# A change to a kernel

A Trainium2 kernel in raw Bass. Each change is traced through the code before it is run; then its result is given, and at the end why.

## The inputs

From the reference program:

~~~python
D_MODEL = 1024
BATCH = 1
SEQ = 256
DEPTH = 2
CHUNK = 64
N_MIXERS = 3
ALPHA = (2.0 * DEPTH) ** 0.25
BETA = (8.0 * DEPTH) ** -0.25
LN_EPS = 1e-5
RMS_EPS = 1e-6
SC_WIDTH = 3
MLA_HEADS = 8
QK_NOPE = 128
QK_ROPE = 64
V_HEAD = 128
Q_LORA = 3 * D_MODEL // 8
KV_LORA = D_MODEL // 4
ROPE_THETA = 10000.0
Q_BLOCK = 128
CONF_WIDTH = 31
D_FF = 4 * D_MODEL
N_A = len(range(0, DEPTH, N_MIXERS))
N_B = len(range(1, DEPTH, N_MIXERS))
N_C = len(range(2, DEPTH, N_MIXERS))
DEPTH_2 = 1
LEFT_CHUNKS = 8
BAND = LEFT_CHUNKS + 1
EPS = 1e-5
D_FF_2 = 2816
SSD_HEADS = 16
SSD_HEAD_DIM = 64
SSD_INNER = SSD_HEADS * SSD_HEAD_DIM
SSD_GROUPS = 2
SSD_STATE = 128
CONV_WIDTH = 4
CONV_DIM = SSD_INNER + 2 * SSD_GROUPS * SSD_STATE
ATT_HEADS = 8
ATT_HEAD_DIM = 64
ATT_INNER = ATT_HEADS * ATT_HEAD_DIM
MAX_REL = 256
MIX_WIDTH = SSD_INNER + ATT_INNER
PROJ_DIM = SSD_INNER + CONV_DIM + SSD_HEADS + 3 * ATT_INNER
_drawn_inputs = setup_inputs
def setup_inputs(seed=0):
    out = dict(first_inputs(seed))
    for name, value in second_inputs(seed + 1).items():
        if name != "x":
            out[name + "_2"] = value
    return out
def setup_inputs(seed=0):
    import zlib
    import numpy as np
    out = dict(_drawn_inputs(seed))
    spreads = {}
    factors = {'mla_g_q': 8.0,
     'mla_g_kv': 8.0,
     'ffn1_norm_2': 5.394,
     'mix_norm_2': 2.936,
     'conv_b_2': 15.315,
     'ssd_norm_2': 27.529,
     'rel_bias_2': 26.563,
     'ffn2_norm_2': 23.028,
     'final_norm_2': 22.773,
     'd_skip_2': 46.108}
    for name, (base, spread) in spreads.items():
        noise = np.random.default_rng([zlib.crc32(name.encode()), seed]).standard_normal(out[name].shape)
        drawn = base * np.exp(spread * noise) if base else spread * noise
        out[name] = __import__('jax').numpy.asarray(drawn.astype(out[name].dtype))
    for name, factor in factors.items():
        out[name] = (out[name] * factor).astype(out[name].dtype)
    return out
~~~

## The kernel

This version passes the check below. Parts that the changes do not touch are left out, as marked.

~~~python
from contextlib import ExitStack
import numpy as np
import concourse.bass as bass
from concourse import mybir
F32 = mybir.dt.float32
F32R = mybir.dt.float32r
BF16 = mybir.dt.bfloat16
ACT = mybir.ActivationFunctionType
ALU = mybir.AluOpType
AX_X = mybir.AxisListType.X
P = 128
TOKENS = 256
# ... lines 13 to 15 left out
HALF = 512
# ... lines 17 to 28 left out
HEADS = 8
NOPE, ROPE, Q_LORA, KV_LORA = 128, 64, 384, 256
# ... lines 31 to 36 left out
ATT_INNER = HEADS * ATT_HD
# ... lines 38 to 50 left out
def shape_constants():
# ... lines 52 to 57 left out
    for d in range(P):
        src, sign = (d + h, -1.0) if d % ROPE < h else (d - h, 1.0)
        c[src, C_SWAP + d] = sign
# ... lines 61 to 65 left out
def two_blocks(nc, t, consts, out):
# ... lines 67 to 78 left out
    S_MLA = S_FF[0] + N_FF
# ... lines 80 to 86 left out
    DQ, KV, UQ, UK, UV, WO = S_MLA, S_MLA + 2, S_MLA + 4, S_MLA + 8, S_MLA + 9, S_MLA + 10
# ... lines 88 to 91 left out
    for m in (KV, KV + 1):
# ... lines 93 to 104 left out
    with ExitStack() as ctx:
# ... lines 106 to 118 left out
        tmp_a = sb("tmp_a", [P, HALF])
        tmp_b = sb("tmp_b", [P, HALF])
        tmp_c = sb("tmp_c", [P, HALF])
        tmp_d = sb("tmp_d", [P, HALF])
# ... lines 123 to 128 left out
        zeros = sb("zeros", [P, HALF], BF16)
# ... lines 130 to 139 left out
        acc = ctx.enter_context(nc.psum_tensor("acc", [P, 4, HALF], F32))
        up_banks = ctx.enter_context(nc.psum_tensor("up", [P, 4, HALF], F32))
        up = [up_banks[:, i, :] for i in range(4)]
        ident = cst[:, C_ID:C_ID + P]
        tri = cst[:, C_TRI:C_TRI + P]
        after = cst[:, C_AFTER:C_AFTER + P]
# ... lines 146 to 148 left out
        at = [0]
        def take(n, *dims):
            a = arena[:, at[0]:at[0] + n]
            at[0] += n
# ... lines 153 to 155 left out
        q_nope = take(HEADS * TOKENS, HEADS, TOKENS)
        k_nope = take(HEADS * TOKENS, HEADS, TOKENS)
        q_rot = take(4 * TOKENS, 4, TOKENS)
        k_rot = take(2 * TOKENS, 2, TOKENS)
        pe_raw = take(2 * TOKENS, 2, TOKENS)
# ... lines 161 to 166 left out
        at[0] = 0
# ... lines 168 to 172 left out
        v_b = take(TILES * HALF, TILES, HALF)
# ... lines 174 to 190 left out
        head_max = sb("head_max", [P, 2, HEADS, 2])
        head_sum = sb("head_sum", [P, 2, HEADS, 2])
# ... lines 193 to 196 left out
        hi_done, lo_done, slab_used = sem("hi_done"), sem("lo_done"), sem("slab_used")
# ... lines 198 to 212 left out
        mla = Sems("mla", "rows latent_ps sumsq rstd latent turned t_hi t_lo pe q_out swapped rotated k_ps k_out v0 v1")
# ... lines 214 to 220 left out
            return w.rearrange("(k p) (c f) -> p k c f", p=P, f=CHUNK_F)
        def down_chunks(w):
            return w.rearrange("(c j p) n -> p c j n", p=P, j=CT)
        def spread(v, n):
            return v.rearrange("(a n) -> a n", a=1).to_broadcast([P, n])
        def raw3(m, a, b):
            return raw[:, m % RING, 0:a * b].rearrange("p (a b) -> p a b", a=a)
        def columns(a, f):
            return a[:, 0, :].rearrange("p (k n) -> p k n", k=KD)[:, :, f * P:(f + 1) * P]
        def main_part(b):
            return up_banks[:, b:b + CT, 0:TOKENS]
        def small_part(b):
            return up_banks[:, b:b + CT, TOKENS:HALF]
        def pair(a):
            return a.rearrange("p (f n) -> p f n", f=CT)
        def heads(a, n=8):
            return a.rearrange("p (h d) -> p h d", h=n)
# ... lines 238 to 244 stand in the diff
        def hybrid_out(g):
            return (half_rows(g), g // 2), hybrid_banks[g % 2][half_rows(g)]
        cum_kept = nc.dram_tensor("cum_kept", (TILES * SSD_HEADS, P), F32, kind="Internal").ap()
        block = ctx.enter_context(nc.Block())
        @block.sync
        def _(sp):
            def load(m, dst, src):
                sp.dma_start(dst, src).then_inc(landed[m % RING], 16)
            def place_free(m):
                if m >= RING:
                    sp.wait_ge(lo_done, m - RING + 1)
            sp.dma_start(cst[:, 0:C_TRI], consts[:, 0:C_TRI]).then_inc(ident_landed, 16)
            for tile in range(TILES):
                sp.dma_start(x_tok[:, tile, :], t["x"][0, tile * P:(tile + 1) * P, :]).then_inc(x_landed[tile], 16)
            w_in = up_view(t["sc_w_in"][0])
            w_out = down_chunks(t["sc_w_out"][0])
            m = S_SC
# ... lines 262 to 275 left out
            def mlp_weights(i):
# ... lines 277 to 279 left out
                for j in range(2):
                    place_free(s + j)
                    load(s + j, raw3(s + j, 4, HALF), first[:, 4 * j:4 * j + 4, 0:HALF])
# ... lines 283 to 302 left out
            def glu_weights(i):
# ... lines 304 to 307 left out
                for j in range(2):
                    place_free(s + j)
                    dst = raw3(s + j, 4, HALF)
# ... lines 311 to 335 left out
            for j in range(2):
                place_free(KV + j)
                dst = raw3(KV + j, 4, KV_COLS)
                load(KV + j, dst[:, :, 0:KV_LORA + ROPE], w[:, 4 * j:4 * j + 4, :])
                load(KV + j, dst[:, :, KV_LORA + ROPE:], w[:, 4 * j:4 * j + 4, KV_LORA:])
            w = up_view(t["mla_w_uq"][0]).rearrange("p k (h c) -> p k h c", h=HEADS)
# ... lines 342 to 369 left out
            for h in range(HEADS):
# ... lines 371 to 377 left out
            for n in range(2 * TILES):
                tile, c = n // 2, slice(n % 2 * HALF, (n % 2 + 1) * HALF)
# ... lines 380 to 386 left out
        def _(pool):
# ... lines 388 to 412 left out
            def root(dst, src, eps):
                n = dst.shape[-1]
                then(nc.gpsimd.tensor_scalar(dst, src, eps, None, ALU.add))
# ... lines 416 to 430 left out
            for n, (c, k) in enumerate(((slice(0, 2), 2), (slice(2, 3), 3), (slice(3, 4), 4))):
# ... lines 432 to 461 left out
            for g in range(4):
                tile, h = g // 2, g % 2
                y = heads(y_tok[:, tile, h * HALF:(h + 1) * HALF])
# ... lines 465 to 467 left out
            def wide_sums(n):
# ... lines 469 to 472 left out
                four = cum_kept[4 * n:4 * n + 4, :].rearrange("(a h) l -> a (h l)", a=1).to_broadcast([P, HALF])
# ... lines 474 to 476 left out
            pool.wait_ge(hy["hank"], 16 * HEADS)
# ... lines 478 to 480 left out
            pool.wait_ge(att[1]["scores"], HEADS)
# ... lines 482 to 490 left out
        def _(act):
# ... lines 492 to 496 left out
            def copy(dst, src, **kw):
                return nc.scalar.activation(dst, src, ACT.Copy, **kw)
            def round_slab(m):
# ... lines 500 to 504 left out
                copy(weight_hi[:, m % RING, 0:width[m]], raw[:, m % RING, 0:width[m]]).then_inc(hi_done, 1)
            def round_slab_at(m, off):
                act.wait_ge(landed[m % RING], off * (16 // RING) + landed_at[m])
                act.wait_ge(slab_used, off + (m - RING + 1))
                copy(weight_hi[:, m % RING, 0:width[m]], raw[:, m % RING, 0:width[m]]).then_inc(hi_done, 1)
            def operand_hi(b, tiles=range(TILES)):
                for tile in tiles:
                    for h in range(2):
                        g = 2 * tile + h
                        act.wait_ge(turned, 4 * b + g + 1)
                        copy(xh[:, 4 * h:4 * h + 4, tile * P:(tile + 1) * P],
                             up[g][:, :].rearrange("p (k n) -> p k n", k=4)).then_inc(operand_high, 1)
            def seed(n, src_ready, factor):
                tile, h = n // 2, n % 2
                act.wait_ge(*src_ready)
                copy(acc[:, n, :], x_tok[:, tile, h * HALF:(h + 1) * HALF], scale=factor).then_inc(seeded, 1)
            def keep_residual(n):
                c = slice((n % 2) * HALF, (n % 2 + 1) * HALF)
                copy(x_tok[:, n // 2, c], acc[:, n, :], scale=0.5).then_inc(norm[5]["resid"], 1)
            def acc_squares(b, last, parts):
                for n in parts:
# ... lines 526 to 530 left out
                    nc.scalar.activation(normed[:, tile, h * HALF:(h + 1) * HALF], acc[:, n, :], ACT.Square,
                                         scale=float(D) ** -0.5, accum_out=mean_sq[:, tile, h:h + 1])\
                        .then_inc(norm[b]["squares"], 1)
            def mean_squares(b, parts):
                for n in parts:
                    tile, h = n // 2, n % 2
                    c = slice(h * HALF, (h + 1) * HALF)
# ... lines 538 to 542 left out
            copy(columns(weight_hi, 0), columns(raw, 0)).then_inc(first_hi, 1)
            act.wait_ge(landed[0], landed_at[0])
            copy(columns(weight_hi, 1), columns(raw, 1)).then_inc(hi_done, 1)
# ... lines 546 to 548 left out
            for c in range(SC_CHUNKS):
                if c == 0:
                    act.wait_ge(cols_turned, 1)
                    copy(cols[:, :], up[3][:, 0:ROWS]).then_inc(cols_ready, 1)
                    act.wait_ge(cols_ready, 1)
                if c < SC_CHUNKS:
# ... lines 555 to 561 left out
                    copy(tmp_a[:, :], up[1][:, :]).then_inc(sc["c_copied"], 1)
# ... lines 563 to 575 left out
                    copy(hh[:, CT * (c % 2):CT * (c % 2) + CT, :],
# ... lines 577 to 584 left out
            def first_chunks(n, s, k, func, src_ready, factor):
# ... lines 586 to 596 left out
                for tile in range(TILES):
                    act.wait_ge(fresh["turned"], TILES * n + tile + 1)
                    copy(hh[:, 0:k, tile * P:(tile + 1) * P], up[2 + tile][:, 0:k * P].rearrange("p (f n) -> p f n", f=k))\
# ... lines 600 to 603 left out
            def mlp_part(i, b):
                s, q, before = S_FF[i], mlp, i * (FF_CHUNKS - 2)
                def small_out(par):
                    copy(pair(tmp_a[:, :]), small_part(2 * par)).then_inc(q["small_out"], 1)
                def hidden_hi(dst):
                    copy(dst, pair(tmp_c[:, :])).then_inc(q["hidden_hi"], 1)
                def end_hidden_hi():
                    copy(end_hi, tmp_c[:, :].rearrange("p (k n) -> p k n", k=2 * CT)).then_inc(q["hidden_hi"], 1)
# ... lines 612 to 638 left out
            def glu_part(i, b):
                s, q, before = S_SG[i], glu, i * (SG_CHUNKS - 1)
                def small_out(dst, b):
                    copy(pair(dst[:, :]), small_part(b)).then_inc(q["small_out"], 1)
                def gate():
                    nc.scalar.activation(tmp_c[:, :], tmp_a[:, :], ACT.Silu).then_inc(q["gate"], 1)
                def hidden_hi(dst):
                    copy(dst, pair(tmp_d[:, :])).then_inc(q["hidden_hi"], 1)
                def end_hidden_hi():
                    copy(end_hi, tmp_d[:, :].rearrange("p (k n) -> p k n", k=2 * CT)).then_inc(q["hidden_hi"], 1)
# ... lines 649 to 698 left out
            operand_hi(2, [0])
            round_slab(S_MLA + 2)
            round_slab(S_MLA + 3)
            operand_hi(2, [1])
            act.wait_ge(slab_used, DQ + 2)
            for tile in range(TILES):
                nc.scalar.activation((tmp_a, tmp_b)[tile][:, 0:Q_LORA],
                                     acc[:, 2 * tile, 0:Q_LORA], ACT.Square, scale=float(Q_LORA) ** -0.5,
                                     accum_out=sumsq[:, tile:tile + 1]).then_inc(mla["sumsq"], 1)
            round_slab(DQ + RING)
            round_slab(DQ + 1 + RING)
            for tile in range(TILES):
                act.wait_ge(mla["latent_ps"], 1 + tile)
                nc.scalar.activation((tmp_c, tmp_d)[tile][:, 0:KV_LORA], acc[:, 2 * tile + 1, 0:KV_LORA], ACT.Square,
                                     scale=float(KV_LORA) ** -0.5, accum_out=sumsq[:, 2 + tile:3 + tile])\
                    .then_inc(mla["sumsq"], 1)
            def latent_hi(g, k, n):
# ... lines 716 to 725 stand in the diff
            for j in range(4):
                act.wait_ge(slab_used, UQ + j + 1)
                if j:
                    act.wait_ge(mla["rotated"], j + 1)
                copy(pe_raw[:, (j + 1) % 2, :], up[2 + j % 2][:, 0:TOKENS], scale=-QK_SCALE).then_inc(mla["pe"], 1)
                copy(q_nope[:, 2 * j:2 * j + 2, :], up[j % 2][:, :].rearrange("p (h n) -> p h n", h=2), scale=-QK_SCALE)\
                    .then_inc(mla["q_out"], 1)
                if j < 2:
                    round_slab(UQ + j + RING)
            round_slab(UQ + 2 + RING)
            for j in range(4):
                if j == 2:
                    round_slab(UQ + 3 + RING)
                if j < 3:
                    act.wait_ge(mla["k_ps"], j + 1)
                else:
                    act.wait_ge(slab_used, UK + 1)
                copy(k_nope[:, 2 * j:2 * j + 2, :], up[j][:, :].rearrange("p (h n) -> p h n", h=2))\
                    .then_inc(mla["k_out"], 1)
            def attention(i, scale, maxima, prob, s_tile, t_bank, o_hi, o_tiles):
                q = att[i]
                def exps(h):
                    act.wait_ge(q["negmax"], maxima * (h + 1))
                    if h >= 2:
                        act.wait_ge(q["turned"], h - 1)
                    S = s_tile(h)
                    nc.scalar.activation(prob[:, h % 2, 0:P], S[:, 0:P], ACT.Exp, scale=scale,
                                         bias=head_max[:, 1, h, 0:1], accum_out=head_sum[:, 0, h, 0:1])\
                        .then_inc(q["probs"], 1)
                    nc.scalar.activation(prob[:, h % 2, P:384], S[:, P:384], ACT.Exp, scale=scale,
                                         bias=head_max[:, 1, h, 1:2], accum_out=head_sum[:, 0, h, 1:2])\
                        .then_inc(q["probs"], 1)
                def turned_out(g):
                    act.wait_ge(q["turned"], g + 1)
                    if g >= 2:
                        act.wait_ge(q["o_ps"], g - 1)
                    copy(prob_t[:, g % 2, :], t_bank[:, 0:384]).then_inc(q["t_out"], 1)
                def output(g):
                    act.wait_ge(q["o_ps"], g + 1)
                    dst, src = o_tiles(g)
                    copy(o_hi(dst), src).then_inc(q["o_hi"], 1)
                return exps, turned_out, output
            exps_a, turned_a, output_a = attention(0, -1.0, 2, prob_a, lambda h: up[h % 2], up[2],
                                                   lambda d: xh[d[0], d[1], :], mla_out)
            for h in range(HEADS + 3):
                if h >= 3:
                    output_a(h - 3)
                if h < HEADS:
                    exps_a(h)
                if 1 <= h <= HEADS:
                    turned_a(h - 1)
                if h == 1:
                    act.wait_ge(slab_used, UV + 1)
                    copy(v_a[:, 0, :].rearrange("p (h n) -> p h n", h=2), acc[:, 0:2, :]).then_inc(mla["v0"], 1)
# ... lines 780 to 809 left out
            for tile in range(TILES):
                act.wait_ge(slab_used, HV + 3)
                copy(v_b[:, tile, 0:VDT // 2], acc[:, 2 * tile, 0:VDT // 2]).then_inc(hy["v_out"], 1)
# ... lines 813 to 839 left out
            def keys_queries(j):
                act.wait_ge(slab_used, HQK + j + 1)
                part = slice(CT * (j % 2), CT * (j % 2) + CT)
                src = up[2 + j % 2][:, :].rearrange("p (f n) -> p f n", f=CT)
                if j < 2:
                    copy(q_b[:, part, :], src, scale=float(ATT_HD) ** -0.5).then_inc(hy["qk_out"], 1)
                else:
                    copy(k_pads[0][half_rows(0), part, :], src[half_rows(0)])
                    copy(k_pads[1][half_rows(1), part, :], src[half_rows(1)]).then_inc(hy["qk_out"], 1)
# ... lines 849 to 851 left out
            nc.scalar.activation(dt_work[:, 7, :], acc[:, 2, 32:64], ACT.Exp).then_inc(hy["decays"], 1)
            keys_queries(0)
            def rows_out(tile):
                for h in range(2):
                    act.wait_ge(hy["xs_ps"], 2 * tile + h + 1)
                    copy(y_tok[:, tile, h * HALF:(h + 1) * HALF], acc[:, 2 * tile + h, :]).then_inc(hy["xs_out"], 1)
            rows_out(0)
            keys_queries(1)
            rows_out(1)
            for g in range(SSD_GROUPS):
                act.wait_ge(hy["cb_ps"], g + 1)
                copy(cb_off[:, g, :], up[g][:, P:2 * P]).then_inc(hy["cb_act"], 1)
            keys_queries(2)
            keys_queries(3)
            exps_b, turned_b, output_b = attention(1, 1.0, 1, prob_b, lambda h: prob_b[:, h % 2, :], acc[:, 2, :],
                                                   lambda d: hh[d[0], d[1], :], hybrid_out)
            for p in range(4):
# ... lines 869 to 876 stand in the diff
                    if n >= 2:
                        act.wait_ge(hy["y_ps"], n - 1)
                    nc.scalar.activation((tmp_c, tmp_d)[n % 2][:, :], (tmp_a, tmp_b)[n % 2][:, :], ACT.Exp)\
# ... lines 880 to 885 stand in the diff
                    act.wait_ge(hy["off_ps"], SSD_GROUPS)
                for tile in range(TILES):
                    copy(z_gate[tile][:, p * TOKENS:(p + 1) * TOKENS], acc[:, 1, tile * TOKENS:(tile + 1) * TOKENS])\
                        .then_inc(hy["z_gate"], 1)
                if p:
                    output_b(2 * p - 1)
            turned_b(HEADS - 1)
            output_b(HEADS - 2)
            act.wait_ge(hy["z_gate"], 4 * TILES)
            for tile in range(TILES):
                nc.scalar.activation(z_gate[tile][:, :], z_gate[tile][:, :], ACT.Silu).then_inc(hy["gate"], 1)
            output_b(HEADS - 1)
            for tile in range(TILES):
                act.wait_ge(hy["y_gated"], 1 + tile)
                nc.scalar.activation(z_gate[tile][:, :], y_tok[:, tile, :], ACT.Square, scale=float(D) ** -0.5,
                                     accum_out=sumsq[:, 2 + tile:3 + tile]).then_inc(hy["sumsq"], 1)
            round_slab(HZ + 3 + RING)
            for g in range(4):
                act.wait_ge(hy["y_ps_t"], g + 1)
                copy(xh[:, 4 * (g // 2):4 * (g // 2) + 4, (g % 2) * P:(g % 2 + 1) * P],
# ... lines 906 to 919 left out
            copy(x_tok[:, 1, HALF:D], x_tok[:, 1, HALF:D], scale=rstd[:, 3:4]).then_inc(norm[7]["resid"], 1)
        @block.vector
        def _(dve):
# ... lines 923 to 959 left out
            HALVES = (slice(0, HALF), slice(HALF, D))
# ... lines 961 to 992 left out
            def rms_norm(b, row, roots, rows_landed, tiles=range(TILES), of_acc=False):
                for tile in tiles:
# ... lines 995 to 998 left out
                    for h, c in enumerate(HALVES):
                        src = acc[:, 2 * tile + h, :] if of_acc else x_tok[:, tile, c]
                        vec.scalar_tensor_tensor(normed[:, tile, c], src, rstd[:, 2 + tile:3 + tile],
# ... lines 1002 to 1148 left out
            def rotate(r, parts):
# ... lines 1150 to 1152 left out
                vec.tensor_tensor(tmp_c[:, 0:TOKENS], pe_raw[:, r % 2, :], cos, ALU.mult)
# ... lines 1154 to 1160 left out
            split_slab(KV + RING)
            split_slab(KV + 1 + RING)
            rotate(0, [(k_rot[c, i, :], c) for i, c in enumerate((slice(0, ROPE), slice(ROPE, P)))])
            for j in range(4):
# ... lines 1165 to 1168 left out
                rotate(j + 1, [(q_rot[:, j, :], slice(0, P))])
# ... lines 1170 to 1185 left out
            def attention(i, prob, s_bank, row_max, o_part, o_lo, o_hi):
                q = att[i]
                def scaled(g):
                    dve.wait_ge(q["probs"], 2 * g + 2)
                    then(vec.reciprocal(head_sum[:, 1, g, :], head_sum[:, 0, g, :]))
                    for a, b, n in ((0, P, 0), (P, 384, 1)):
                        vec.tensor_scalar(prob[:, g % 2, a:b], prob[:, g % 2, a:b], head_sum[:, 1, g, n:n + 1], None,
                                          ALU.mult).then_inc(q["normed"], 1)
                def maxima(h):
                    dve.wait_ge(q["scores"], h + 1)
                    row_max(h, s_bank[h % 2])
                def output(g):
                    dve.wait_ge(q["o_hi"], g + 1)
                    dst, src = o_part(g)
                    rest(o_lo(dst), src, o_hi(dst)).then_inc(q["o_lo"], 1)
                return scaled, maxima, output
            scaled_a, maxima_a, output_a = attention(0, prob_a, up[0:2], smallest, mla_out, lambda d: xl[d[0], d[1], :],
                                                     lambda d: xh[d[0], d[1], :])
            for h in range(HEADS + 3):
                if 1 <= h <= HEADS:
                    scaled_a(h - 1)
                if h < HEADS:
# ... lines 1208 to 1242 left out
            for tile in range(TILES):
                sl = slice(tile * SSD_HEADS, (tile + 1) * SSD_HEADS)
# ... lines 1245 to 1260 left out
            for tile in range(TILES):
                sl = slice(tile * SSD_HEADS, (tile + 1) * SSD_HEADS)
# ... lines 1263 to 1288 left out
            def dt_rows(tile):
                for h in range(2):
# ... lines 1291 to 1293 left out
                    vec.tensor_tensor(heads(xdt[:, tile, h * HALF:(h + 1) * HALF]), heads(acc[:, g, :]),
# ... lines 1295 to 1313 left out
                                  per_head(dt_work[:, 7, SSD_HEADS + 8 * g:SSD_HEADS + 8 * g + 8]), ALU.mult)\
                    .then_inc(hy["off_taken"], 1)
            dve.wait_ge(hy["off_taken"], SSD_GROUPS)
            for g in range(SSD_GROUPS):
                y = y_tok[:, 1, g * HALF:(g + 1) * HALF]
                vec.tensor_tensor(y, y, (tmp_c, tmp_d)[g][:, :], ALU.add).then_inc(hy["y_sum"], 1)
            dve.wait_ge(hy["y_sum"], SSD_GROUPS)
            dve.wait_ge(hy["cb"], 5)
            scaled_b, maxima_b, output_b = attention(1, prob_b, up[2:4], biased, hybrid_out, lambda d: hl[d[0], d[1], :],
                                                     lambda d: hh[d[0], d[1], :])
            def add_scan(p):
                g, tile = p % 2, p // 2
                y = y_tok[:, tile, g * HALF:(g + 1) * HALF]
                dve.wait_ge(hy["y_ps"], 2 * p + 2)
                vec.tensor_tensor(y, acc[:, 0, :], y, ALU.add).then_inc(hy["y_sum"], 1)
            for p in range(4):
                g, tile = p % 2, p // 2
# ... lines 1331 to 1337 stand in the diff
                    dve.wait_ge(hy[f"cum_wide{n % 2}"], 16 * (n // 2 + 1))
                    for q in range(4):
# ... lines 1340 to 1345 stand in the diff
                    cb = cb_diag[:, 2 * g + tile:2 * g + tile + 1, :].to_broadcast([P, 4, P])
                    vec.tensor_tensor(w, w, cb, ALU.mult).then_inc(hy["seg_w"], 1)
                scaled_b(2 * p)
                scaled_b(2 * p + 1)
                if p:
# ... lines 1351 to 1358 stand in the diff
                y = y_tok[:, tile, :]
                dve.wait_ge(hy["y_sum"], 4 + 2 * tile)
                dve.wait_ge(hy["gate"], tile + 1)
                vec.tensor_tensor(y, y, z_gate[tile][:, :], ALU.mult).then_inc(hy["y_gated"], 1)
                if tile == 0:
                    output_b(HEADS - 1)
            for c in HALVES:
                for tile in range(TILES):
                    y = y_tok[:, tile, :]
                    dve.wait_ge(hy["rstd"], tile + 1)
                    vec.scalar_tensor_tensor(y[:, c], y[:, c], rstd[:, tile:tile + 1], gain2[:, c], ALU.mult, ALU.mult)\
                        .then_inc(hy["y_n"], 1)
            def y_rest(g):
                tile, f = g % 2, g // 2
                dve.wait_ge(hy["y_hi"], g + 1)
                rest(xl[:, 4 * f:4 * f + 4, tile * P:(tile + 1) * P], up[g][:, :].rearrange("p (k n) -> p k n", k=4),
                     xh[:, 4 * f:4 * f + 4, tile * P:(tile + 1) * P]).then_inc(hy["y_lo"], 1)
# ... lines 1376 to 1400 left out
        def _(pe):
# ... lines 1402 to 1404 left out
            def up_block(dst, m, col, step, k_tiles, x_tile=0, w_tile=0, first=True, last=True):
                for k in range(k_tiles):
# ... lines 1407 to 1411 left out
                    ins = mm(dst, w_l, xh[:, x_tile + k, :], start=False, stop=last and k == k_tiles - 1)
# ... lines 1413 to 1463 left out
            def down_block(m, s_h, s_l, j, tile, halves, first, last):
                cut = slice(tile * P, (tile + 1) * P)
                c = [slice(j * D + h * HALF, j * D + (h + 1) * HALF) for h in halves]
# ... lines 1467 to 1469 left out
            def down_product(m, s_h, s_l, k_tiles, between=None):
                for j in range(k_tiles):
# ... lines 1472 to 1476 left out
            def last_products(b, k_tiles, slabs, before=None, turn=None):
                def run(tile, n, halves, last):
                    m, s_h, s_l, _ = slabs[n]
                    for j in range(k_tiles):
                        if tile and (n, halves[0], j) == before:
                            turn()
                        ins = down_block(m, s_h, s_l, j, tile, halves, False, last and j == k_tiles - 1)
# ... lines 1484 to 1498 left out
            def turn_tile(b, src, tile):
                if b == 0:
                    pe.wait_ge(x_landed[tile], 16)
                for h in range(2):
                    if b:
                        pe.wait_ge(norm[b]["tok"], 2 * tile + h + 1)
                    for j in range(4):
                        f = (4 * h + j) * P
                        ins = nc.tensor.transpose(up[2 * tile + h][:, j * P:(j + 1) * P], src[:, tile, f:f + P], ident)
                    ins.then_inc(turned, 1)
# ... lines 1509 to 1512 left out
            for tile in range(TILES):
                turn_tile(0, x_tok, tile)
            m = S_SC
            for c in range(SC_CHUNKS):
# ... lines 1517 to 1523 left out
                    first_product(m + 2, up[2])
                else:
                    weights(m)
                    if c >= 2:
                        pe.wait_ge(sc["y_made"], c - 1)
                    up_product(m, up[3 if c % 2 else 0])
                    weights(m + 1)
                    pe.wait_ge(sc["c_copied"], c)
                    up_product(m + 1, up[1])
                    weights(m + 2)
                    pe.wait_ge(sc["ch_made"], c)
                    up_product(m + 2, up[2])
                m += 3
                if c >= 2:
                    weights(m)
                    pe.wait_ge(sc["chunk"], c - 1)
                    pe.wait_ge(seeded, 4)
                    down_product(m, *hidden(c % 2), CT)
# ... lines 1542 to 1548 stand in the diff
                    at = (f - k_tiles[j][0]) * n * len(dst)
                    return [(d, slice(at + i * n, at + (i + 1) * n)) for i, d in enumerate(dst)]
                for j, ks in enumerate(k_tiles):
                    weights(m + j)
                    for f in ks:
                        if f % 4 == 0:
                            pe.wait_ge(operand_high, 4 * b + 2 * tile + f // 4 + 1)
# ... lines 1556 to 1564 stand in the diff
                            ins = mm(d, xl[:, f, cut], weight_hi[:, (m + j) % RING, c], start=False, stop=f == KD - 1,
                                     **open_group)
                    if tile:
                        ins.then_inc(slab_used, 1)
# ... lines 1569 to 1575 stand in the diff
                    for tile in range(TILES):
                        pe.wait_ge(fresh["hidden"], TILES * n + tile + 1)
                        for f in range(k):
                            c = slice(f * P, (f + 1) * P)
                            ins = nc.tensor.transpose(up[2 + tile][:, c], (tmp_c, tmp_d)[tile][:, c], ident)
                        ins.then_inc(fresh["turned"], 1)
                weights(s + 2)
                wide_product(s + 2, 0, turn_hidden)
                pe.wait_ge(seeded, 4 * SEEDS[n] + 4)
                pe.wait_ge(*ready)
            SEEDS = (1, 3, 4, 5)
            def mlp_part(i, b, src, at, turn):
                s, q, before = S_FF[i], mlp, i * FF_CHUNKS
                first_chunks(i, b - 1, src, s, 4, (q["chunk"], before + 2))
                with pe.Fori(0, MLP_PASSES) as it:
                    for j in range(4):
                        m = s + 3 + j
                        weights(m, 4 * it)
# ... lines 1594 to 1604 left out
                last_products(b, CT, [(m + 2 + n, *rows, lambda c=before + FF_CHUNKS - 2 + n: pe.wait_ge(q["chunk"], c))
                                      for n, rows in enumerate((hidden(1), hidden(0), end_hidden()))], at, turn)
            def glu_part(i, b, src, at=None, turn=None):
                s, q, before, sums = S_SG[i], glu, i * (SG_CHUNKS + 1), 2 * i * (SG_CHUNKS - 1)
                first_chunks(2 + i, b - 1, src, s, CT, (q["chunk"], before + 2))
# ... lines 1610 to 1633 left out
                last_products(b, CT, [(m + 3 + n, *rows, lambda c=before + SG_CHUNKS - 1 + n: pe.wait_ge(q["chunk"], c))
                                      for n, rows in enumerate((hidden(0), hidden(1), end_hidden()))], at, turn)
            mlp_part(0, 2, x_tok, (2, 0, 0), lambda: turn_tile(2, x_tok, 0))
            def token_product(m, dst, n, step, k_tiles, x_tile, first, last, tiles=range(TILES)):
                for tile in tiles:
                    for k in range(k_tiles):
                        c = k * step
                        cut = slice(tile * P, (tile + 1) * P)
                        ins = token_block([dst(tile)], xh[:, x_tile + k, cut], xl[:, x_tile + k, cut],
                                          [weight_hi[:, m % RING, c:c + n]], [weight_lo[:, m % RING, c:c + n]],
                                          first and k == 0, last and k == k_tiles - 1)
                return ins
            def key_latent(j, tile):
                return token_product(KV + j, lambda t: acc[:, 2 * t + 1, 0:KV_LORA], KV_LORA, KV_COLS, 4, 4 * j,
                                     j == 0, j == 1, [tile])
            fresh_product(2, DQ, BY_FOUR, [acc[:, 0, 0:Q_LORA]], Q_LORA, 0)
            turn_tile(2, x_tok, 1)
            fresh_product(2, DQ, BY_FOUR, [acc[:, 2, 0:Q_LORA]], Q_LORA, 1)
            for tile in range(TILES):
                for j in range(2):
                    weights(KV + j)
                    ins = key_latent(j, tile)
                ins.then_inc(mla["latent_ps"], 1)
            for j in range(2):
                up_block(up[0][:, 0:TOKENS], KV + j, KV_LORA, KV_COLS, 4, 4 * j, 0, j == 0, j == 1)\
                    .then_inc(slab_used, 1)
            def partner(r):
                pe.wait_ge(mla["pe"], r + 1)
                if r:
                    pe.wait_ge(mla["rotated"], r + 1)
                mm(acc[:, 3, 0:TOKENS], swap, pe_raw[:, r % 2, :], start=True, stop=True).then_inc(mla["swapped"], 1)
            for g in range(3):
                pe.wait_ge(mla["latent"], TILES if g < 2 else 2 * TILES)
                blocks = (((0, 0), (0, 1), (1, 0), (1, 1)), ((2, 0), (2, 1)), ((0, 0), (0, 1), (1, 0), (1, 1)))[g]
                src = latent_kv if g == 2 else latent_q
# ... lines 1669 to 1675 stand in the diff
                if j == 1:
                    pe.wait_ge(mla["t_lo"], 3)
                if j >= 2:
                    pe.wait_ge(mla["q_out"], j - 1)
# ... lines 1680 to 1696 stand in the diff
                        pe.wait_ge(q[scores_read], per_head_read * (h - 1))
                    S = s_bank[h % 2]
                    score(h, 0, S[:, 0:P])
                    score(h, 1, S[:, P:384]).then_inc(q["scores"], 1)
                def turn_probs(g):
                    pe.wait_ge(q["normed"], 2 * g + 2)
                    if g:
                        pe.wait_ge(q["t_out"], g)
                    for n in range(3):
                        ins = nc.tensor.transpose(t_bank[:, n * P:(n + 1) * P], prob[:, g % 2, n * P:(n + 1) * P], ident)
# ... lines 1707 to 1713 stand in the diff
                    mm(o[:, P:TOKENS], v(1, g), prob_t[:, g % 2, TOKENS:384], start=False, stop=True,
                       skip_group_check=True).then_inc(q["o_ps"], 1)
                def step(g, between=None):
                    if g < HEADS:
                        turn_probs(g)
                    if g + 2 < HEADS:
                        scores(g + 2)
                    if between:
                        between()
                    if g:
                        outputs(g - 1)
                return scores, step
            def mla_score(h, tile, dst):
                queries, keys = slice(tile * P, (tile + 1) * P), slice(0, (tile + 1) * P)
                mm(dst, q_nope[:, h, queries], k_nope[:, h, keys], start=True, stop=False, skip_group_check=True)
                mm(dst, q_rot[:, h // 2, queries], k_rot[:, h % 2, keys], start=False, stop=False, skip_group_check=True)
                return mm(dst[:, tile * P + P - ATTN_CHUNK:tile * P + P], mask_row[:, :], mask_ones[:, :], start=False,
                          stop=True, skip_group_check=True)
            def latent_rows(c):
                return (lambda j, cut: xh[:, CT * c + j, cut]), (lambda j, cut: xl[:, CT * c + j, cut])
            def heads_out(c):
                pe.wait_ge(att[0]["o_lo"], CT * c + 2)
            pe.wait_ge(pool_ready, 4)
# ... lines 1737 to 1743 stand in the diff
            for k in range(KKV):
                for tile in range(TILES):
                    cut = slice(tile * P, (tile + 1) * P)
                    c = [slice(k * D + h * HALF, k * D + (h + 1) * HALF) for h in range(2)]
                    ins = token_block([acc[:, 2 * tile + h, :] for h in range(2)],
                                      xh[:, KQ + k, cut], xl[:, KQ + k, cut],
                                      [weight_hi[:, UV % RING, x] for x in c], [weight_lo[:, UV % RING, x] for x in c],
                                      k == 0, k == KKV - 1)
            ins.then_inc(slab_used, 1)
            def values_ready():
                pe.wait_ge(mla["v0"], 1)
                pe.wait_ge(mla["v1"], 1)
            def first_rows(c):
                weights(WO + c)
                heads_out(c)
                pe.wait_ge(seeded, 12)
                down_product(WO + c, *latent_rows(c), CT)
            pe.wait_ge(mla["k_out"], 4)
            for g in range(HEADS + 1):
# ... lines 1763 to 1768 left out
            last_products(3, CT, [(WO + c, *latent_rows(c), lambda c=c: heads_out(c)) for c in (2, 3)],
                          (1, 1, 1), lambda: turn_tile(3, x_tok, 0))
            mlp_part(1, 4, x_tok, None, None)
            turn_tile(4, normed, 0)
            glu_part(0, 5, normed, (1, 0, 1), lambda: turn_tile(5, normed, 0))
            pe.wait_ge(norm[5]["resid"], TILES)
            fresh_product(5, HV, VDT_K, [acc[:, n, 0:VDT // 2] for n in (0, 1)], VDT // 2, 0, lambda: turn_tile(5, normed, 1))
            pe.wait_ge(norm[5]["resid"], 2 * TILES)
            fresh_product(5, HV, VDT_K, [acc[:, n, 0:VDT // 2] for n in (2, 3)], VDT // 2, 1)
# ... lines 1778 to 1817 left out
            for g in range(SSD_GROUPS):
                mm(acc[:, g, :], cb_off[:, g, :], xdt_end[:, g * HALF:(g + 1) * HALF], start=True, stop=True)\
# ... lines 1820 to 1835 left out
            def hybrid_score(h, tile, dst):
                queries, keys = slice(tile * P, (tile + 1) * P), slice(0, (tile + 1) * P)
                return mm(dst, q_b[:, h // 2, queries], k_pads[h % 2][:, h // 2, keys], start=True, stop=True,
                          skip_group_check=True)
            scores, step = attention(1, hybrid_score, "negmax", 1, prob_b, lambda kt, h: v_b[:, kt, h // 2 * P:(h // 2 + 1) * P],
# ... lines 1841 to 1877 left out
            step(HEADS - 1)
            step(HEADS, first_tile)
# ... lines 1880 to 1887 left out
            pe.wait_ge(att[1]["t_out"], HEADS)
            first_rows_of(1).then_inc(slab_used, 1)
            weights(HWO + 1)
            pe.wait_ge(att[1]["o_lo"], HEADS)
# ... lines 1892 to 1895 left out
            last_products(6, CT, [(HWO + 2 + c, *latent_rows(c), lambda c=c: pe.wait_ge(hy["y_lo"], 4 if c > 1 else 2))
                                  for c in (1, 2, 3)], (2, 0, 0), lambda: turn_tile(6, normed, 0))
# ... lines 1898 to 1917 left out
~~~

## The check

Each version is built for the chip and then run in the instruction-level simulator with its race detector on. The run must end, and the outputs must be finite and agree with the reference within bounds. A version can fail by a data race, a semaphore race, a deadlock, NaN or inf, wrong values, a read of memory that it has not written, or a refusal by the build. The simulator fills memory that was never written with NaN and refuses most reads of bytes that still belong to an earlier tile.

## Change 1, to the kernel above

~~~diff
--- before.py
+++ after.py
@@ -238,7 +238,7 @@
         def per_head(a, n=8):
             return a.unsqueeze(2).to_broadcast([P, n, SSD_HD])
         def mla_out(g):
-            return (slice(0, P), g), up[3][:, 0:TOKENS]
+            return (slice(0, P), g), up[0 if g == HEADS - 2 else 1 if g == HEADS - 1 else 3][:, 0:TOKENS]
         def half_rows(g):
             return slice(ATT_HD * (g % 2), ATT_HD * (g % 2) + ATT_HD)
         hybrid_banks = (up[0][:, 0:TOKENS], up[1][:, 0:TOKENS])
@@ -716,10 +716,10 @@
                 act.wait_ge(mla["turned"], g + 1)
                 copy(xh[:, k:k + n, :], up[1 + g][:, 0:n * TOKENS].rearrange("p (k n) -> p k n", k=n))\
                     .then_inc(mla["t_hi"], 1)
+            act.wait_ge(slab_used, KV + 2)
+            copy(pe_raw[:, 0, :], up[0][:, 0:TOKENS]).then_inc(mla["pe"], 1)
             latent_hi(0, 0, 2)
             latent_hi(1, 2, 1)
-            act.wait_ge(slab_used, KV + 2)
-            copy(pe_raw[:, 0, :], up[0][:, 0:TOKENS]).then_inc(mla["pe"], 1)
             latent_hi(2, 3, 2)
             round_slab(KV + RING)
             round_slab(KV + 1 + RING)
@@ -869,8 +869,8 @@
                 exps_b(2 * p)
                 if p:
                     turned_b(2 * p - 1)
-                exps_b(2 * p + 1)
                 if p:
+                    exps_b(2 * p + 1)
                     output_b(2 * p - 2)
                 for n in (2 * p, 2 * p + 1):
                     act.wait_ge(hy["seg"], 4 * (n + 1))
@@ -880,6 +880,8 @@
                         .then_inc(hy["exp"], 1)
                 if p:
                     round_slab(HZ + p - 1 + RING)
+                else:
+                    exps_b(1)
                 turned_b(2 * p)
                 act.wait_ge(slab_used, HZ + p + 1)
                 if p == 0:
@@ -1331,7 +1333,7 @@
                 maxima_b(2 * p)
                 if p:
                     add_scan(p - 1)
-                maxima_b(2 * p + 1)
+                    maxima_b(2 * p + 1)
                 if p >= 2:
                     output_b(2 * p - 3)
                 for n in (2 * p, 2 * p + 1):
@@ -1340,6 +1342,8 @@
                         row = (tmp_a, tmp_b)[n % 2][:, q * P:(q + 1) * P]
                         vec.tensor_scalar(row, row, cum_head(tile, 4 * (n % 4) + q), 0.0, ALU.subtract, ALU.min)\
                             .then_inc(hy["seg"], 1)
+                if p == 0:
+                    maxima_b(1)
                 for n in (2 * p, 2 * p + 1):
                     dve.wait_ge(hy["exp"], n + 1)
                     w = (tmp_c, tmp_d)[n % 2][:, :].rearrange("p (h l) -> p h l", h=4)
@@ -1351,8 +1355,8 @@
                     output_b(2 * p - 2)
                 if p < 3:
                     split_slab(HZ + p - 1 + RING)
+            add_scan(3)
             output_b(HEADS - 3)
-            add_scan(3)
             output_b(HEADS - 2)
             split_slab(HZ + 2 + RING)
             for tile in range(TILES):
@@ -1542,7 +1546,7 @@
                     m += 1
             last_products(1, CT, [(m + j, *hidden(j), lambda c=SC_CHUNKS - 1 + j: pe.wait_ge(sc["chunk"], c))
                                   for j in range(2)], (1, 1, 1), lambda: turn_tile(1, x_tok, 0))
-            def fresh_product(b, m, k_tiles, dst, n, tile, middle=lambda: None):
+            def fresh_product(b, m, k_tiles, dst, n, tile, middle=lambda: None, at=0):
                 open_group = dict(skip_group_check=True)
                 cut = slice(tile * P, (tile + 1) * P)
                 def pieces(j, f):
@@ -1556,9 +1560,10 @@
                         for d, c in pieces(j, f):
                             mm(d, xh[:, f, cut], weight_hi[:, (m + j) % RING, c], start=f == 0, stop=False, **open_group)
                             mm(d, xh[:, f, cut], weight_lo[:, (m + j) % RING, c], start=False, stop=False, **open_group)
-                middle()
                 for j, ks in enumerate(k_tiles):
                     for f in ks:
+                        if f == at:
+                            middle()
                         if f % 4 == 0:
                             pe.wait_ge(operand_low, 4 * b + 2 * tile + f // 4 + 1)
                         for d, c in pieces(j, f):
@@ -1569,7 +1574,7 @@
                 return ins
             BY_FOUR = (range(0, 4), range(4, KD))
             def first_chunks(n, b, src, s, k, ready):
-                fresh_product(b, s, BY_FOUR, [acc[:, 0, :]], HALF, 0, lambda: turn_tile(b, src, 1))\
+                fresh_product(b, s, BY_FOUR, [acc[:, 0, :]], HALF, 0, lambda: turn_tile(b, src, 1), (0, 0, 6, 0)[n])\
                     .then_inc(fresh["sum"], 1)
                 fresh_product(b, s, BY_FOUR, [acc[:, 1, :]], HALF, 1)
                 def turn_hidden():
@@ -1669,7 +1674,7 @@
                 for n, (k, tile) in enumerate(blocks):
                     ins = nc.tensor.transpose(up[1 + g][:, n * P:(n + 1) * P], src[:, tile, k * P:(k + 1) * P], ident)
                 ins.then_inc(mla["turned"], 1)
-            partner(0)
+            pe.wait_ge(mla["pe"], 1)
             pe.wait_ge(mla["t_lo"], 2)
             for j in range(4):
                 weights(UQ + j)
@@ -1680,17 +1685,18 @@
                 for f in range(2):
                     up_block(up[j % 2][:, f * TOKENS:(f + 1) * TOKENS], UQ + j, f * NOPE, UQ_COLS, KQ)
                 up_block(up[2 + j % 2][:, 0:TOKENS], UQ + j, 2 * NOPE, UQ_COLS, KQ).then_inc(slab_used, 1)
-                if j:
+                if j < 3:
                     partner(j)
             weights(UK)
-            pe.wait_ge(mla["q_out"], 4)
             for j in range(4):
+                if j < 2:
+                    pe.wait_ge(mla["q_out"], 3 + j)
                 for f in range(2):
                     ins = up_block(up[j][:, f * TOKENS:(f + 1) * TOKENS], UK, (2 * j + f) * NOPE, D, KKV, KQ)
                 ins.then_inc(mla["k_ps"] if j < 3 else slab_used, 1)
-                if j == 1:
-                    partner(4)
-            def attention(i, score, scores_read, per_head_read, prob, v, s_bank, t_bank, o_dst, o_banks):
+                if j < 2:
+                    partner(3 + j)
+            def attention(i, score, scores_read, per_head_read, prob, v, s_bank, t_bank, o_dst, o_banks, own_banks=HEADS):
                 q = att[i]
                 def scores(h):
                     if h >= 2:
@@ -1707,7 +1713,7 @@
                     ins.then_inc(q["turned"], 1)
                 def outputs(g):
                     pe.wait_ge(q["t_out"], g + 1)
-                    if g >= o_banks:
+                    if o_banks <= g < own_banks:
                         pe.wait_ge(q["o_lo"], g - o_banks + 1)
                     o = o_dst(g)
                     mm(o, v(0, g), prob_t[:, g % 2, 0:TOKENS], start=True, stop=False, skip_group_check=True)
@@ -1737,7 +1743,7 @@
             pe.wait_ge(mla["rotated"], 6)
             pe.wait_ge(mla["k_out"], 2)
             scores, step = attention(0, mla_score, "probs", 2, prob_a, lambda kt, h: v_a[:, kt, h * P:(h + 1) * P], up[0:2], up[2],
-                                     lambda h: up[3][:, 0:TOKENS], 1)
+                                     lambda h: mla_out(h)[1], 1, HEADS - 2)
             scores(0)
             scores(1)
             weights(UV)
~~~

### Trace

1. Hunks in order.
 - `mla_out` sends head 6 to up[0] and head 7 to up[1].
 - ACT copies `pe_raw[:, 0, :]` before `latent_hi(0)` and `latent_hi(1)`.
 - ACT at p=0 runs `exps_b(1)` after the two segment exps.
 - DVE at p=0 runs `maxima_b(1)` after the segment subtractions.
 - DVE runs `add_scan(3)` before `output_b(5)`.
 - `fresh_product` calls `middle()` at f == at in its second loop; at is 6 for n=2.
 - PE replaces `partner(0)` by a wait, shifts each partner one product later, and splits the q_out wait.
 - PE `outputs` waits on o_lo only for `o_banks <= g < own_banks`; MLA passes 1 and 6.

2. MLA banks. Heads 0 to 5 stay in up[3]; `outputs(1)` to `outputs(5)` wait for o_lo 1 to 5 as before. Does `outputs(6)` overwrite live scores in up[0]? Scores use `s_bank[h % 2]`, so scores(6) was the last in up[0]. `outputs(6)` waits t_out 7. ACT's seventh t_out follows turned 7, which PE raises after normed 14. DVE reaches normed 14 after probs 14, so `exps_a(6)` has read up[0], and negmax before it means the maxima have too. For head 7 the chain is t_out 8, turned 8, normed 16, probs 16, over up[1]. During `outputs(6)` ACT may read up[2] or up[3], other banks than up[0]; the PSUM page puts collisions at bank and quadrant.

3. Are the new output banks read before reuse? ACT waits o_ps g+1, DVE waits o_hi g+1, and both take the source from the same `mla_out`. ACT's `output_a(6)` and `output_a(7)` come at h=9 and 10, after `exps_a(7)`. The next printed writer of up[0] and up[1] is `turn_tile(3, x_tok, 0)` at (1, 1, 1), in the tile 1 pass of `last_products`. By then `heads_out(3)` has waited o_lo 8. The first matmul has start=True, so stale written-bits in these banks are cleared. prob_t stays guarded by ACT's wait on o_ps g-1.

4. Moved pe_raw copy. It waits slab_used KV+2, raised by PE after the up[0] blocks and before any latent transpose, so the wait depends on no later ACT work. The transposes go to up[1], up[2], up[3], and the copy reads up[0]. PE still waits pe 1 before UQ j=0 overwrites up[0], and t_lo 2 before up[2]; t_lo 3 precedes j=1's write of up[1] and up[3].

5. The partner chain by hand. `rotate(0)` gives rotated 2, later ones one each, ending at 6.
 - After UQ 0: `partner(0)`, pe 1 already met.
 - After UQ 1: `partner(1)` needs pe 2 (ACT j=0, slab_used UQ+1) and rotated 2 (`rotate(0)`, after swapped 1).
 - UQ 2 needs q_out 1; `partner(2)` needs pe 3 (ACT j=1, which needs rotated 2) and rotated 3.
 - UQ 3 needs q_out 2, reached in ACT j=1.
 - UK 0 needs q_out 3: ACT j=2 needs slab_used UQ+3 and rotated 3, both reachable. `partner(3)` needs pe 4 and rotated 4, from `rotate(2)`, whose partner is issued.
 - UK 1 needs q_out 4: ACT j=3 needs slab_used UQ+4 and rotated 4. `partner(4)` needs pe 5 and rotated 5, from `rotate(3)`, after swapped 4.
 
 Every wait names an earlier PE action, so no cycle appears among printed lines. The lines of the DVE loop before `rotate(j + 1)` are left out.

6. Buffers of that chain. pe_raw[0] is rewritten by ACT j=1 after rotated 2, so both partner(0) and `rotate(0)` have read it; pe_raw[1] is rewritten at j=2 after rotated 3. acc[:, 3] is rewritten by `partner(r)` after rotated r+1, when `rotate(r-1)` has finished; UV rewrites it after rotated 6. UK 0 writes up[0] after q_out 3, which covers ACT's last read of up[0]; ACT j=3 reads up[1] and up[3], untouched until q_out 4. UK 2 writes up[2], whose last reader was the pe_raw copy of ACT j=2, ahead of q_out 3 on ACT's strict FIFO and long before q_out 4. UK 3 writes up[3], read in ACT j=3 by the pe copy, which precedes the q_out 4 copy on that FIFO.

7. Hybrid attention at p=0. DVE: `maxima_b(0)`, seg 1 to 8, `maxima_b(1)`, exp waits 1 and 2, then `scaled_b(0)` and `scaled_b(1)`. ACT: `exps_b(0)`, waits seg 4 and seg 8, raises exp 1 and 2, `exps_b(1)` on negmax 2, then `turned_b(0)`. Could each wait for the other? DVE reaches seg 8 without ACT's `exps_b(1)`; ACT reaches exp 2 without `maxima_b(1)`. `scaled_b(1)` needs probs 4, after exp 2. `maxima_b(1)` needs scores 2, which formerly had to arrive before any segment, so PE needs no segment for it. prob_b[:, 1] has no prior user in the hybrid attention. For p≥1 both sequences are unchanged.

8. `add_scan(3)` first. It waits y_ps 8 and reads acc[:, 0] and y_tok; `output_b(5)` reads a hybrid bank and writes hl, disjoint. Could PE need o_lo 6 before y_ps 8? After p=3, DVE has done outputs 0 to 4, so o_lo is 5. If `o_banks` is 2, matching the two hybrid banks (the call's tail is left out), `outputs(6)` needs 5 and only `outputs(7)`, in `step(HEADS)`, needs 6. The p=3 product's place on PE is in left-out lines; the printed calls `step(HEADS - 1)` and `step(HEADS, first_tile)` follow that region, and `between()` runs before `outputs(7)`. Printed text shows no cycle, though this is not fully closed.

9. `middle` placement. With at=0 it fires at the first f of the second loop, exactly the old point, provided each f occurs once. BY_FOUR covers 0 to 7 once; VDT_K's definition is left out, but `pieces` subtracts `k_tiles[j][0]`, consistent with a partition. For n=2, `glu_part(0, 5, normed, ...)` gives b=4: lo at f=4 waits operand_low 18, the second half of tile 0, and at f=6 `turn_tile(4, normed, 1)` waits tok 3 and 4. Tile 0's operands come from up[0] and up[1], turned before `glu_part`, so the lo halves need nothing from tile 1; `operand_hi` also takes tile 0 first. The transposes write up[2] and up[3], apart from the open group in acc[:, 0]. The tile 1 xh columns written next are disjoint from the tile 0 columns still being read. The second `fresh_product` waits operand_high 19, after the turn.

10. Legality. The new destinations are 256 fp32 columns within one PSUM bank, written by TensorE and read by ScalarE and VectorE, as the Trainium skill's PSUM page allows. `partner` runs between the UK groups and writes another bank. The tuple index n runs 0 to 3. `mla_out` is defined before the PE block.

11. Weighing. No printed wait closes a cycle and each overwritten bank has its readers ordered first. The riskiest new access is `outputs(6)` into up[0], closed by `pe.wait_ge(q["t_out"], g + 1)` through normed and probs. The residual doubt is a hang from `add_scan(3)` or the DVE lines left out around the rotations. The forecast is a pass.

Verdict before the run: it passes the check (chance of passing: 86 in 100).

### Result

The version passed the check. It also gave the right result on a Trainium2 chip.

## Why change 1 passed

A near version failed with a data race:

~~~text
PsumBankConflict: PSUM bank conflict (core 0): PE WRITE(up) and the earlier Activation READ(up) both use PSUM bank 4, partitions 0-31, and nothing orders them: the earlier instruction is Activation instruction #131 and engine PE is only synchronized with Activation instructions through #130.
Prior Instruction I-1017 : ACT Activation wait:S[slab_used]>=52 out=[dt.float32@arena_set+5632:[[10368, 128], [1, 256]]] in=[dt.float32@up_set:[[2048, 128], [1, 256]], 0, 1, 0] func=ActivationFunctionType.Copy  update:S[mla_pe]++1
[cut]
~~~

From that version to this one:

~~~diff
--- before.py
+++ after.py
@@ -717,8 +717,8 @@
                 copy(xh[:, k:k + n, :], up[1 + g][:, 0:n * TOKENS].rearrange("p (k n) -> p k n", k=n))\
                     .then_inc(mla["t_hi"], 1)
+            act.wait_ge(slab_used, KV + 2)
+            copy(pe_raw[:, 0, :], up[0][:, 0:TOKENS]).then_inc(mla["pe"], 1)
             latent_hi(0, 0, 2)
             latent_hi(1, 2, 1)
-            act.wait_ge(slab_used, KV + 2)
-            copy(pe_raw[:, 0, :], up[0][:, 0:TOKENS]).then_inc(mla["pe"], 1)
             latent_hi(2, 3, 2)
             round_slab(KV + RING)
@@ -1675,4 +1675,5 @@
                     ins = nc.tensor.transpose(up[1 + g][:, n * P:(n + 1) * P], src[:, tile, k * P:(k + 1) * P], ident)
                 ins.then_inc(mla["turned"], 1)
+            pe.wait_ge(mla["pe"], 1)
             pe.wait_ge(mla["t_lo"], 2)
             for j in range(4):
~~~

The easiest place to break is bank up[0] between the key latent and the first query product. ACT reads it in `copy(pe_raw[:, 0, :], up[0][:, 0:TOKENS])`; PE then overwrites it at j=0 with `up_block(up[j % 2]...)`. Before the change, `partner(0)` stood ahead of that loop and its `pe.wait_ge(mla["pe"], r + 1)` ordered the two. The change moves `partner(0)` after the j=0 products, so another line must order the two in place of the wait that left with it, and `pe.wait_ge(mla["pe"], 1)` does.

The near version lacks that line and has the copy after `latent_hi(1, 2, 1)`. There `pe.wait_ge(mla["t_lo"], 2)` did not cover the later copy. The message names the ACT read exactly: wait `S[slab_used]>=52`, update `S[mla_pe]++1`, input at the start of `up`, with PE synchronized only through ACT #130 while the copy is #131. The PE write is not named; it is likely the first j=0 block.

The new wait suffices by itself, since the copy increments `pe` on completion. The copy now also stands before `latent_hi(1, 2, 1)`, so the wait for `t_lo` 2 would probably cover it as well; the move without the wait was not run. The deciding rule, from the PSUM page and the message, is that two engines' accesses to one bank and quadrant must be ordered.

The trace in hindsight. The forecast was right. Step 4 decided it: it noted that PE still waits for pe 1 before UQ j=0 overwrites up[0], though step 11 named `outputs(6)` as the riskiest access instead.

Step 1 is false in "shifts each partner one product later": only `partner(0)` and `partner(3)` move, to after UQ 0 and UK 0; `partner(1)`, `partner(2)` and `partner(4)` still follow UQ 1, UQ 2 and UK 1. Step 5 lists the right places.

Steps 3, 5, 8 and 9 leaned on left-out lines: the rest of `last_products`, the DVE loop before the rotations, the PE loop with `o_banks`, and `VDT_K`. The pass settles the doubts about `add_scan(3)` and the rotation chain: neither hangs in the simulator, and the chip run gave the right result.

To carry over. When a call that contains a semaphore wait is moved past a write to a PSUM bank, check whether that wait was what ordered the write after another engine's read, and find the line that now does so.
